# A change to a kernel

A Trainium2 kernel in raw Bass. Each change is traced through the code before it is run; then its result is given, and at the end why.

## The inputs

From the reference program:

~~~python
D_MODEL = 1024
BATCH = 1
SEQ = 256
DEPTH = 2
CHUNK = 64
N_A_LAYERS = max(1, DEPTH // 2)
N_B_LAYERS = DEPTH - N_A_LAYERS
GLA_HEADS = 4
GLA_DK = D_MODEL // 2 // GLA_HEADS
GLA_DV = D_MODEL // GLA_HEADS
GLA_GATE_RANK = 16
GLA_GATE_TAU = 16.0
GLA_HK = GLA_HEADS * GLA_DK
GLA_HV = GLA_HEADS * GLA_DV
GLA_IN = 2 * GLA_HK + 2 * GLA_HV + GLA_GATE_RANK
DIFF_HEADS = 8
DIFF_DH = D_MODEL // (2 * DIFF_HEADS)
DIFF_DV = 2 * DIFF_DH
DIFF_QK = DIFF_HEADS * DIFF_DH
Q_BLOCK = 128
REL_BUCKETS = 32
REL_MAX_DIST = 128
MOE_GROUPS = 4
MOE_EXPERTS_PER_GROUP = 4
MOE_EXPERTS = MOE_GROUPS * MOE_EXPERTS_PER_GROUP
MOE_TOPK = 2
MOE_FF = D_MODEL // 2
DEEPNORM_ALPHA = (2.0 * DEPTH) ** 0.25
DEEPNORM_BETA = (8.0 * DEPTH) ** -0.25
LN_EPS = 1e-5
NEG_INF = -1e30
D_CONV = 256
CONV_GROUPS = 4
CONV_WIDTH = 3
D_GMLP = 256
GMLP_HEADS = 4
GMLP_HEAD_DIM = D_GMLP // GMLP_HEADS
GMLP_CHUNK = 128
HEAD_DIM = 64
NSA_HEADS = 8
NSA_KV_HEADS = 2
NSA_GROUP = NSA_HEADS // NSA_KV_HEADS
def setup_inputs(seed=0):
    out = dict(first_inputs(seed))
    for name, value in second_inputs(seed + 1).items():
        if name != "x":
            out[name + "_2"] = value
    return out
def setup_inputs(seed=0):
    import zlib
    import numpy as np
    out = dict(_drawn_inputs(seed))
    spreads = {}
    factors = {'b_lam_k1': 8.0, 'b_lam_q2': 8.0, 'b_g_sub': 3.939, 'ck_b1_2': 2.935}
    for name, (base, spread) in spreads.items():
        noise = np.random.default_rng([zlib.crc32(name.encode()), seed]).standard_normal(out[name].shape)
        drawn = base * np.exp(spread * noise) if base else spread * noise
        out[name] = jnp.asarray(drawn.astype(out[name].dtype))
    for name, factor in factors.items():
        out[name] = (out[name] * factor).astype(out[name].dtype)
    return out
~~~

## The kernel

This version passes the check below. Parts that the changes do not touch are left out, as marked.

~~~python
import concourse.bass as bass
from concourse import mybir
from contextlib import ExitStack, contextmanager
import math
D = 1024
FF = 2816
CAP = 128
ALPHA = 4.0 ** 0.25
EPS = 1e-5
NEG = -1e30
C_ID, C_J, C_M, C_CAUS, C_VIS, C_TRI, C_OH, C_SEL, C_CADD, C_CMUL, C_I4, C_ONE = (
    0, 128, 256, 384, 512, 640, 768, 1152, 1154, 1186, 1218, 1222)
# ... lines 13 to 49 left out
    def then_inc(self, sem, by):
        return self
# ... lines 52 to 58 left out
    def wait_ge(self, sem, value):
        if self.e is not None and self.met.get(sem, 0) < value:
            self.met[sem] = value
            self.e.wait_ge(sem, value)
# ... lines 63 to 100 left out
def build(nc, A, cst_d, out):
# ... lines 102 to 106 left out
    AX = mybir.AxisListType
# ... lines 108 to 112 left out
    def at_(name, shape, dt, off):
        return nc.alloc_sbuf_tensor_at(name, shape, dt, offset=off)
# ... lines 115 to 118 left out
    NR, NS = 7, 4
# ... lines 120 to 127 left out
    gb_o = take(8192)
# ... lines 129 to 133 left out
    X = at_("X", [128, 2, 1024], f32, X_o)
# ... lines 135 to 141 left out
    gb = at_("gb", [128, 2, 1024], f32, gb_o)
    cst = at_("cst", [128, C_N], f32, cst_o)
    def small(name, shape, dt=f32):
        n = 4
        for s in shape[1:]:
            n *= s
        return at_(name, shape, dt, take(n))
# ... lines 149 to 159 stand in the diff
    st6 = small("st6", [128, 2, 2, 6])
    mv = small("mv", [128, 2, 2])
# ... lines 162 to 186 left out
    b1 = small("b1", [128, 2])
# ... lines 188 to 190 left out
    PS = [ctx.enter_context(nc.psum_tensor(f"ps{i}", [128, 512], f32)) for i in range(8)]
    def semaphore(name):
        return ctx.enter_context(nc.semaphore(name))
    unit_used = semaphore("unit_used")
    pe_done = semaphore("pe_done")
    act_done = semaphore("act_done")
    dve_done = semaphore("dve_done")
# ... lines 198 to 205 left out
    def tick(sem, *name, by=1):
        count[sem] = count.get(sem, 0) + by
        if name:
            point[name] = (sem, count[sem])
        return by
    def on(*name):
        return final.get(name, (None, 0)) if not final else final[name]
    def own(sem):
        return (sem, count.get(sem, 0))
    where, tenant, held, turn = {}, {}, set(), [0]
    def bank(pe, *name, hold=False):
        for _ in range(8):
            b = turn[0] % 8
            turn[0] += 1
            if b not in held:
                break
        else:
            raise RuntimeError("no bank")
        if b in tenant:
            pe.wait_ge(*on("free", *tenant[b]))
        tenant[b] = name
        where[name] = b
        if hold:
            held.add(b)
        return b
    def free(sem, *name):
        point[("free", *name)] = own(sem)
    units = []
    jobs = {}
    def plan(name, view, nk, n, per=None):
# ... lines 236 to 243 left out
        jobs[name] = js
# ... lines 245 to 251 left out
        jobs[name] = [len(units) + i for i in range(4)]
# ... lines 253 to 303 left out
    def groups(name, skew=False, hold=0):
# ... lines 305 to 316 left out
    def round_units(act, upto):
        while rounded[0] < min(upto + 1, NU):
# ... lines 319 to 321 left out
            if i >= NS:
                act.wait_ge(*on("used", i - NS))
            act.activation(Whi[:, i % NS, 0:m * n], raw[:, i % NR, 0:m * n], ACT.Copy).then_inc(
                w_rounded, tick(w_rounded, "rounded", i))
            rounded[0] += 1
    def rest_units(dve, upto):
        while rested[0] < min(upto + 1, NU):
            i = rested[0]
            _, m, n, _, _ = units[i]
            h = Whi[:, i % NS, 0:m * n]
            if i not in pool_units:
                dve.wait_ge(*on("rounded", i))
                dve.tensor_tensor(Wlo[:, i % NR, 0:m * n], raw[:, i % NR, 0:m * n], h.bitcast(f32),
                                  ALU.subtract).then_inc(w_rest, tick(w_rest, "rest", i))
            rested[0] += 1
    def rest_unit_pool(pool, i):
        if i < NU:
            _, m, n, _, _ = units[i]
            pool.wait_ge(*on("rounded", i))
            pool.tensor_tensor(Wlo[:, i % NR, 0:m * n], raw[:, i % NR, 0:m * n],
                               Whi[:, i % NS, 0:m * n].bitcast(f32),
                               ALU.subtract).then_inc(w_rest_pool, tick(w_rest_pool, "rest", i))
    def load_units(sp, a, b):
        for i in range(a, b):
            ap, m, n, _, _ = units[i]
            if i >= NR:
# ... lines 348 to 354 stand in the diff
        pe.wait_ge(*on("rest", i))
        for q in range(m):
            if q == at:
                what()
# ... lines 359 to 369 stand in the diff
        for z, group in enumerate(groups(name, skew, hold)):
            for t in range(nt):
                for i in group:
# ... lines 373 to 379 stand in the diff
    def product(name, t):
        return on("prod", jobs[name][-1], t)
    def job_act(act, name, evac, nt=2, skew=False, hold=0, after=False):
        gs_ = groups(name, skew, hold)
        for z, group in enumerate(gs_):
            round_units(act, group[-1])
            for t in range(nt):
# ... lines 387 to 390 left out
            ahead = not hold or z < len(gs_) - 1
            if ahead and not after:
                round_units(act, group[-1] + NS)
# ... lines 394 to 396 left out
    def job_dve(dve, name, evac, nt=2, skew=False, hold=0, after=False):
# ... lines 398 to 450 left out
    def turn_pe(pe, name, blocks):
# ... lines 452 to 454 left out
        x.then_inc(pe_done, tick(pe_done, *name))
    def turned(name, n):
        return PS[where[name]][:, 0:n * 128].rearrange("p (k n) -> p k n", n=128)
    def split_act(act, name, dst, src):
        act.wait_ge(*on(*name))
        act.activation(dst, src, ACT.Copy).then_inc(act_done, tick(act_done, "hi", *name))
    def split_dve(dve, name, dst, src, high):
        dve.wait_ge(*on("hi", *name))
        dve.tensor_tensor(dst, src, high.bitcast(f32), ALU.subtract).then_inc(
# ... lines 464 to 468 left out
    def x_in_act(act, t):
        act.wait_ge(*on("landed", f"x{t}"))
        for g in range(2):
            act.activation(XTh[cols(4 * g, 4, t)], xs[:, t, 4 * g:4 * g + 4, :], ACT.Copy).then_inc(
# ... lines 473 to 491 left out
    def x_ready(v):
        def ready(pe, k, t):
# ... lines 494 to 501 left out
    def bc(v, *dims):
        return bass.AP(v.tensor, v.offset, [list(v.ap[0]), *[list(d) for d in dims]])
# ... lines 504 to 575 left out
    def outer_pe(pe, v, name, ready, order=(0, 4), hold=3):
        js = jobs[name]
        bs = [[bank(pe, name, t, hf, hold=True) for t in range(2)] for hf in range(2)]
# ... lines 579 to 594 left out
    def outer_act(act, v, name, hold=3):
# ... lines 596 to 601 left out
    def outer_dve(dve, v, name, hold=3):
# ... lines 603 to 616 left out
    def ffn_pe(pe, a, l, v, split=True):
        ready = x_ready(v - 1)
        def turn(c):
# ... lines 620 to 625 left out
        for c in range(6):
            second = (lambda: second_pe(pe, v - 1)) if c == 0 else None
# ... lines 628 to 638 left out
    def ffn_act(act, a, l, v, split=True):
        def turn(c):
# ... lines 641 to 643 left out
        for c in range(6):
            n, name = CH[c][1] - CH[c][0], ("fgate", a, l, c)
            def gate(t, b):
# ... lines 647 to 666 left out
    def ffn_dve(dve, a, l, v, split=True):
        def turn(c):
# ... lines 669 to 730 left out
    def gla_pe(pe):
        ready = x_ready(0)
# ... lines 733 to 739 left out
        def q_turn():
            pe.wait_ge(*on("landed", "cst"))
            for g in range(2):
                b = bank(pe, "gqT", g)
                for h in range(2):
                    for t in range(2):
                        pe.wait_ge(*on("gq", t))
                        x = pe.transpose(PS[b][:, (h * 2 + t) * 128:(h * 2 + t + 1) * 128],
                                         gP[:, t, (2 * g + h) * 128:(2 * g + h + 1) * 128], cst[:, C_ID:C_ID + 128])
                x.then_inc(pe_done, tick(pe_done, "gqT", g))
# ... lines 750 to 797 left out
        def run(n, **k):
            return job_pe(pe, ("gla", n), xt_h, xt_l, ready, **k)
# ... lines 800 to 926 left out
    def gla_dve(dve):
# ... lines 928 to 983 left out
        def run(n):
            return job_dve(dve, ("gla", n), None, after=True)
# ... lines 986 to 1052 left out
        P = MAIN[l]
# ... lines 1054 to 1079 left out
    def route_pe(pe, l, v):
        b = bank(pe, "logits", l, hold=True)
        name, ready = ("gate", l, 0, 0), x_ready(v)
        js = jobs[name]
        bs = [bank(pe, name, t, hold=True) for t in range(2)]
        def logits(t):
            for g in range(2):
                pe.wait_ge(*on("lo", "xT", v, t, g))
            first = True
            for k in range(8):
                for a, w in ((XTh, rwh), (XTh, rwl), (XTl, rwh)):
                    x = pe.matmul(PS[b][:, 32 * t:32 * t + 20], a[:, k, t * 128:(t + 1) * 128], w[:, k, :],
                                  start=first, stop=(k == 7 and a is XTl))
                    first = False
            x.then_inc(pe_done, tick(pe_done, "logits_mm", l))
        def gate(u, t):
# ... lines 1096 to 1328 left out
    def moe_pool(pool, l, v):
        pool.wait_ge(*on("comb", l))
        for t in range(2):
            pool.tensor_scalar(Y[:, t, :], X[:, t, :], ALPHA, None, ALU.mult).then_inc(
                pool_done, tick(pool_done, "y0", l))
        overflow_pool(pool, l, pool.soon())
    def moe_pe(pe, l, v):
        P = MAIN[l]
# ... lines 1337 to 1341 left out
        for g in range(4):
            par = g % 2
            ps = slice(par * 128, par * 128 + 128)
            def xh(k, t):
                return XGh[g // 2][:, k, ps]
            def xl(k, t):
# ... lines 1348 to 1352 left out
            def ready(pe, k, t):
# ... lines 1354 to 1383 left out
    def moe_act(act, l, v):
        P = MAIN[l]
# ... lines 1386 to 1391 left out
        for g in range(4):
            for j in range(4):
                name = ("gate", l, g, j)
                def gate(t, b):
# ... lines 1396 to 1402 left out
            for hf in range(2):
                name = ("down", l, g, hf)
                def evac(t, b):
# ... lines 1406 to 1408 left out
                    act.activation(Ygh[:, hf * 512:hf * 512 + 512], PS[b][:, :], ACT.Copy).then_inc(
                        act_done, tick(act_done, P.name, "yg_hi", g, hf))
                for z in job_act(act, name, evac, 1, hold=int((g, hf) == (3, 1))):
# ... lines 1412 to 1420 left out
    def moe_dve(dve, l, v):
        P = MAIN[l]
# ... lines 1423 to 1431 stand in the diff
                def up(t, b):
                    up_dve(dve, P, g, j, b, (name, t), product(name, t))
                for z in job_dve(dve, ("gate", l, g, j), None, 1) if g + j else ():
                    if z == 0 and j > 0:
                        c = slice(4 * j - 4, 4 * j)
# ... lines 1437 to 1444 left out
            for hf in range(2):
                name = ("down", l, g, hf)
                def evac(t, b):
                    c = slice(hf * 512, hf * 512 + 512)
                    dve.wait_ge(*on(P.name, "yg_hi", g, hf))
                    dve.tensor_tensor(Ygl[:, c], PS[b][:, :], Ygh[:, c].bitcast(f32), ALU.subtract).then_inc(
# ... lines 1451 to 1492 left out
        P = OVER[l]
# ... lines 1494 to 1497 left out
        P = OVER[l]
# ... lines 1499 to 1509 left out
    def overflow_act(act, l, place):
        P = OVER[l]
        act.wait_ge(*on("flag", l))
        met = dict(act.met)
        with act.taken(flag[0:1, 0:1], f"over{l}_act", place):
            over_before(act, l, V_OF[l])
            for i, (name, v, k, nk) in enumerate(over_steps(l)):
# ... lines 1517 to 1523 left out
                act.activation(ohi[:, :], oraw[:, :], ACT.Copy).then_inc(P.act, tick(P.act, P.name, "ohi", i))
# ... lines 1525 to 1539 left out
        P = OVER[l]
# ... lines 1541 to 1569 left out
        P = OVER[l]
# ... lines 1571 to 1609 left out
        turn[0] = t0
    dT = at_("df_T", [128, 8, 256], f32, big_o)
    kz = at_("df_kz", [128, 2, 8, 256], f32, big_o + 8192)
# ... lines 1613 to 1645 left out
    def diff_pe(pe):
        ready = x_ready(2)
# ... lines 1648 to 1655 left out
        def scores(h):
            pe.wait_ge(*on("dTs", 3, h // 4))
            pe.wait_ge(*on("kz"))
            for t in range(2):
                kn = 128 * (t + 1)
# ... lines 1661 to 1726 left out
    def diff_act(act):
# ... lines 1728 to 1736 left out
        def part(m, j):
# ... lines 1738 to 1745 left out
            else:
                for odd in range(2):
                    ps = slice(64 * odd, 64 * odd + 64)
# ... lines 1749 to 1759 left out
        def exps(h):
            for t in range(2):
                kn = 128 * (t + 1)
# ... lines 1763 to 1828 left out
    def diff_dve(dve):
        def zeros():
            for odd in range(2):
                ps = slice(64 * (1 - odd), 64 * (1 - odd) + 64)
# ... lines 1833 to 1854 left out
        def scores(h):
            dve.wait_ge(*own(dve_done))
            for t in range(2):
                kn = 128 * (t + 1)
# ... lines 1859 to 1866 left out
        def weights(h):
            if h:
                dve.wait_ge(*on("flip", h - 1))
            for t in range(2):
                kn = 128 * (t + 1)
# ... lines 1872 to 1874 left out
                dve.tensor_scalar(dW[:, t, 0:kn], dS[:, t, 0, 0:kn], dsm[:, t, 0:1], None, ALU.mult).then_inc(
# ... lines 1876 to 1879 left out
                dve.scalar_tensor_tensor(dW[:, t, 0:kn], dS[:, t, 1, 0:kn], dsm[:, t, 1:2], dW[:, t, 0:kn],
                                         ALU.mult, ALU.add).then_inc(dve_done, tick(dve_done, "dW", h, t))
# ... lines 1882 to 1888 left out
        def tail_a(j):
            sv = dss[:, :, 4 * j:4 * j + 4]
            dve.tensor_scalar(sv, sv, 1.0 / 128, EPS, ALU.mult, ALU.add).then_inc(dve_done, tick(dve_done, "dss", j))
        def tail_b(j):
            sv = dss[:, :, 4 * j:4 * j + 4]
            dve.wait_ge(*on("drr", j))
            for t in range(2):
                o = Y[:, t, 512 * j:512 * j + 512].rearrange("p (h n) -> p h n", h=4)
                dve.tensor_tensor(o, o, bc(sv[:, t, 0:1], (1, 4), (0, 128)), ALU.mult).then_inc(
                    dve_done, tick(dve_done, "dO", j, t))
        def out_turn(j):
            for t in range(2):
                n, c = ("doT", j, t), cols(4 * j, 4, t)
                dve.wait_ge(*on("hi", *n))
                dve.scalar_tensor_tensor(XTl[c], turned(n, 4), gs[:, 0:1], XTh[c].bitcast(f32), ALU.mult,
                                         ALU.subtract).then_inc(dve_done, tick(dve_done, "lo", *n))
# ... lines 1905 to 1939 left out
        for z in outer_dve(dve, 3, ("df", "out"), hold=2):
# ... lines 1941 to 1946 left out
                out_turn(1)
    class Mixer:
# ... lines 1949 to 1956 stand in the diff
            self.peT = area("mx_peT", [128, 2, 16])
# ... lines 1958 to 1964 stand in the diff
            self.sm = area("mx_sm", [128, 2, 8])
# ... lines 1966 to 1971 stand in the diff
            self.w1 = (at_(f"mx_w1k{l}", [128, 16, 128], f32, B_o), at_(f"mx_w1v{l}", [128, 16, 128], f32, Y_o))
            self.S = [at_(f"mx_S{l}{i}", [128, 8, 256], f32, (B_o, Y_o)[i]) for i in range(2)]
# ... lines 1974 to 1978 left out
    def mixer_pool(pool, l, v):
        M = MX[l]
# ... lines 1981 to 1993 left out
        fetch(pool, "mx", cw[:, :, :], A["conv_w_2"][l])
        fetch(pool, "mx", gbs[:, :], A["gmlp_b_2"][l])
        fetch(pool, "mx", M.glg[:, 0, :], pbc(A["gmlp_ln_g_2"][l]))
        fetch(pool, "mx", M.glg[:, 1, :], pbc(A["gmlp_ln_b_2"][l]))
        point[("mx", l)] = point[("landed", "mx")]
# ... lines 1999 to 2003 left out
        pool.tensor_tensor(XTl[c], M.OT[:, 1], XTh[c].bitcast(f32), ALU.subtract).then_inc(
            pool_done, tick(pool_done, "lo", "mo", l, 1))
        pool.wait_ge(*on("lo", "mb", l, 1))
        load_gb(pool, v)
# ... lines 2008 to 2014 stand in the diff
                for g in range(2):
                    b = bank(pe, "window", l, i, g)
                    for t in range(2):
                        c = 768 + (2 * i + g) * 128
# ... lines 2019 to 2033 stand in the diff
                for q in range(2):
                    for t in range(2):
                        c = 1280 + (2 * g + q) * 128
                        pe.wait_ge(*on("mP", l, "q", t))
                        x = pe.transpose(PS[b][:, (q * 2 + t) * 128:(q * 2 + t + 1) * 128], P[:, t, c:c + 128],
                                         cst[:, C_ID:C_ID + 128])
                x.then_inc(pe_done, tick(pe_done, "qT", l, g))
        def keys_cmp():
            b = bank(pe, "kc", l)
            pe.wait_ge(*on("zeros", l))
            pe.wait_ge(*on("hgs", l, 0))
            pe.matmul(PS[b][:, 0:32], M.w2[:, 0:2, :].rearrange("p a d -> p (a d)"), M.hg[:, 0].rearrange("p g n -> p (g n)"),
                      start=True, stop=True).then_inc(pe_done, tick(pe_done, "kc", l))
            b = bank(pe, "vc", l)
            pe.wait_ge(*on("hgr", l))
            pe.matmul(PS[b][:, 0:64], M.hgr[:, :, :].rearrange("p r n -> p (r n)"), M.w2[:, 2, :],
                      start=True, stop=True).then_inc(pe_done, tick(pe_done, "vc", l))
        def k_turn():
            b = bank(pe, "kT", l)
            for i, c in enumerate((2048, 2304)):
                for t in range(2):
                    pe.wait_ge(*on("mP", l, ("kv", "kw")[i], t))
                    x = pe.transpose(PS[b][:, (i * 2 + t) * 128:(i * 2 + t + 1) * 128], P[:, t, c:c + 128],
                                     cst[:, C_ID:C_ID + 128])
# ... lines 2058 to 2069 stand in the diff
            pe.wait_ge(*on("mcw", l))
            for t in range(2):
                x = pe.transpose(PS[b][:, t * 128:(t + 1) * 128], M.Sc[:, t].rearrange("p h n -> p (h n)"),
                                 cst[:, C_ID:C_ID + 128])
            x.then_inc(pe_done, tick(pe_done, "wc", l))
# ... lines 2075 to 2090 stand in the diff
        def flip(i):
            g, t = ITEMS[i]
            u = i % 2
            nbl = 2 * (t + 1)
            for rr in heads(t):
# ... lines 2096 to 2102 left out
                x.then_inc(pe_done, tick(pe_done, "wt", l, i, rr))
        def values(i):
# ... lines 2105 to 2119 left out
            x.then_inc(pe_done, tick(pe_done, "mo", l, i))
# ... lines 2121 to 2127 left out
        def gmlp():
            for t in range(2):
                b = bank(pe, "gs", l, t)
                pe.wait_ge(*on("gwT", l))
                pe.wait_ge(*on("gn", l, t))
                for h in range(4):
                    x = pe.matmul(PS[b][:, h * 64:(h + 1) * 64], M.gwT[:, h, :], P[:, t, 1024 + h * 64:1088 + h * 64],
                                  start=True, stop=True)
                x.then_inc(pe_done, tick(pe_done, "gs", l, t))
        def conv():
            for i, c in enumerate((512, 256)):
# ... lines 2139 to 2144 left out
                x.then_inc(pe_done, tick(pe_done, "conv", l, i))
# ... lines 2146 to 2153 left out
            if k == 4:
                pe.wait_ge(*on("lo", "mo", l, t))
        def run(n, **k):
# ... lines 2157 to 2173 stand in the diff
            if z == 1:
                flip_cmp()
                turn_(1)
        for z in run("ca"):
            if z == 0:
# ... lines 2179 to 2188 stand in the diff
            if z == 0:
# ... lines 2190 to 2196 stand in the diff
            def f(t, b):
                act.wait_ge(*product(name, t))
                act.activation(P[:, t, c:c + w], PS[b][:, 0:w], func).then_inc(act_done, tick(act_done, "mP", l, n, t))
                if n == "kw":
# ... lines 2201 to 2204 left out
        def evac_q(t, b):
            dst = P[:, t, 1280:1792].rearrange("p (r g d) -> p g r d", r=4, g=2)
            src = PS[b][:, :].rearrange("p (g r d) -> p g r d", r=4, g=2)
            act.wait_ge(*product(("mx", l, "q"), t))
            for g in range(2):
# ... lines 2210 to 2248 stand in the diff
            act.activation(C, C, ACT.Exp).then_inc(act_done, tick(act_done, "mce", l))
        def flip_cmp():
            act.wait_ge(*on("wc", l))
            act.activation(M.wcT[:, :, :], turned(("wc", l), 2), ACT.Copy).then_inc(act_done, tick(act_done, "wcs", l))
            free(act_done, "wc", l)
        def exps(i):
            g, t = ITEMS[i]
            kn = 128 * (t + 1)
            u = i % 2
            for rr in heads(t):
                n = ("ms", l, i, rr)
                s = PS[where[n]][:, :].rearrange("p (r m n) -> p r m n", m=2, n=kn)
                act.wait_ge(*on("mmax", l, i, rr))
                for j, r in enumerate(rr):
                    for m in range(2):
                        act.activation(M.S[u][:, 2 * r + m, 0:kn], s[:, j, m, :], ACT.Exp,
                                       bias=M.nm[:, u, 2 * r + m:2 * r + m + 1],
# ... lines 2266 to 2268 left out
        def flip(i):
            g, t = ITEMS[i]
            for rr in heads(t)[1::2]:
# ... lines 2272 to 2274 left out
                act.activation(M.wT[:, r0:r0 + 4, :], turned(n, 4), ACT.Copy).then_inc(
# ... lines 2276 to 2279 left out
        def values(i):
            g, t = ITEMS[i]
            act.wait_ge(*on("mo", l, i))
            ps = slice(64 * g, 64 * g + 64)
            act.activation(M.OT[ps, t, :, :], turned(("mo", l, i), 4)[ps], ACT.Copy).then_inc(
# ... lines 2285 to 2293 left out
        def split_o(t):
            c = cols(4, 4, t)
            act.wait_ge(*on("mos", l, 2 + t))
            act.wait_ge(*on("used", jobs["mx", l, "cb"][-1]))
            act.activation(XTh[c], M.OT[:, t], ACT.Copy).then_inc(act_done, tick(act_done, "hi", "mo", l, t))
        def split_y():
            act.wait_ge(*on("yc", l))
            act.activation(XTh[:, 0:2, :], M.yc[:, :, :], ACT.Copy).then_inc(act_done, tick(act_done, "hi", "my", l))
# ... lines 2302 to 2304 left out
        def run(n, ev, **k):
            return job_act(act, ("mx", l, n), ev, after=True, **k)
        for z in run("kv", evac("kv", 1792), skew=True):
# ... lines 2308 to 2321 stand in the diff
            if z == 1:
                flip_cmp()
                turn_(1)
        for z in run("ca", evac("ca", 0)):
# ... lines 2326 to 2329 left out
        for z in run("cb", evac("cb", 512)):
# ... lines 2331 to 2335 left out
        for z in outer_act(act, v, ("mx", l, "out")):
            if z == 0:
                split_y()
                split_b()
    def mixer_dve(dve, l, v):
# ... lines 2341 to 2349 stand in the diff
            for t in range(2):
                s = P[:, t, 1792:2048]
                src = bc(s, (64, 4), (0, 2), (1, 64))
# ... lines 2353 to 2355 left out
        def windows():
            dve.wait_ge(*on("pein", l))
            for i in range(2):
                for g in range(2):
                    b = where[("window", l, i, g)]
                    dve.wait_ge(*on("window", l, i, g))
                    for l2 in range(2):
                        ps = slice(64 * l2, 64 * l2 + 64)
                        src = bc(PS[b][ps, l2:l2 + 1], (2, 16), (16, 15))
                        pb = bc(M.peT[ps, i, :], (1, 16), (0, 15))
                        dve.tensor_tensor(M.kpe[ps, i, :, g, :], src, pb, ALU.add).then_inc(
                            dve_done, tick(dve_done, "kpe", l))
                    free(dve_done, "window", l, i, g)
        def prep_gw():
# ... lines 2370 to 2376 stand in the diff
                              bc(cst[:, C_OWN:C_OWN + 1], (1, 8), (0, 2), (0, 64)), ALU.mult).then_inc(
                dve_done, tick(dve_done, "vcs", l))
            free(dve_done, "vc", l)
        def scores_cmp():
            C = M.Sc[:, :, :, 0:15]
# ... lines 2382 to 2390 stand in the diff
            dve.tensor_tensor(C, C, bc(M.cn[:, 0:1], (8, 2), (1, 8), (0, 15)), ALU.add).then_inc(
                dve_done, tick(dve_done, "mcd", l))
        def weights_cmp():
            C = M.Sc[:, :, :, 0:15]
            dve.wait_ge(*on("mce", l))
            dve.tensor_reduce(M.cn[:, :], C, AX.X, ALU.add).then_inc(dve_done, tick(dve_done))
            dve.tensor_tensor(C, C, bc(cst[:, C_CMUL:C_CMUL + 1], (16, 2), (0, 8), (1, 15)), ALU.mult).then_inc(
# ... lines 2398 to 2400 left out
            for t in range(2):
                dve.wait_ge(*on("gl", l, t))
                dve.wait_ge(*own(dve_done))
                s8 = bc(M.cn[:, 8 * t:8 * t + 1], (2, 4), (1, 2))
                dve.tensor_tensor(s8, s8, bc(M.gl[:, t, 0:1], (3, 4), (12, 2)), ALU.mult).then_inc(
                    dve_done, tick(dve_done))
            dve.wait_ge(*own(dve_done))
            dve.tensor_tensor(C, C, bc(M.cn[:, 0:1], (8, 2), (1, 8), (0, 15)), ALU.mult).then_inc(
                dve_done, tick(dve_done, "mcw", l))
        def scores(i):
            g, t = ITEMS[i]
            kn = 128 * (t + 1)
            u = i % 2
            for rr in heads(t):
                n, c, nh = ("ms", l, i, rr), 2 * rr[0], len(rr)
                dve.wait_ge(*on(*n))
                dve.tensor_reduce(M.nm[:, u, c:c + 2 * nh], PS[where[n]][:, :].rearrange("p (a n) -> p a n", n=kn),
                                  AX.X, ALU.max, negate=True).then_inc(dve_done, tick(dve_done, "mmax", l, i, rr))
        def weights(i):
            g, t = ITEMS[i]
            kn = 128 * (t + 1)
# ... lines 2422 to 2451 left out
        def gmlp_norm():
            for t in range(2):
                s = P[:, t, 1024:1280]
                dve.wait_ge(*on("mP", l, "uv", t))
# ... lines 2456 to 2459 left out
                dve.tensor_scalar(rs[:, t, 0:1], mv[:, t, 1:2], EPS, None, ALU.add).then_inc(
                    dve_done, tick(dve_done, "gvar", l))
            for t in range(2):
                s = P[:, t, 1024:1280]
                dve.wait_ge(*on("mx", l))
                dve.scalar_tensor_tensor(s, s, mv[:, t, 0:1], M.glg[:, 0, :], ALU.subtract, ALU.mult).then_inc(
# ... lines 2466 to 2468 left out
                dve.scalar_tensor_tensor(s, s, rs[:, t, 1:2], M.glg[:, 1, :], ALU.mult, ALU.add).then_inc(
                    dve_done, tick(dve_done, "gn", l, t))
        def gmlp():
            for t in range(2):
                b = where[("gs", l, t)]
                dve.wait_ge(*on("gs", l, t))
                for h in range(4):
                    u = P[:, t, 768 + h * 64:832 + h * 64]
                    dve.scalar_tensor_tensor(u, PS[b][:, h * 64:(h + 1) * 64], gbs[:, h:h + 1], u, ALU.add,
                                             ALU.mult).then_inc(dve_done, tick(dve_done, "yb", l, t))
                free(dve_done, "gs", l, t)
# ... lines 2480 to 2484 left out
        def conv():
# ... lines 2486 to 2490 left out
            for j in range(2):
# ... lines 2492 to 2494 left out
                for i in (1, 2):
                    dve.wait_ge(*own(dve_done))
                    dve.scalar_tensor_tensor(M.yc[:, j, :], M.zc[:, j, i:i + 256], cw[:, j, i:i + 1], M.yc[:, j, :],
                                             ALU.mult, ALU.add).then_inc(dve_done, tick(dve_done))
# ... lines 2499 to 2505 left out
        def split_y():
            dve.wait_ge(*on("hi", "my", l))
            dve.tensor_tensor(XTl[:, 0:2, :], M.yc[:, :, :], XTh[:, 0:2, :].bitcast(f32), ALU.subtract).then_inc(
# ... lines 2509 to 2513 left out
        def run(n, **k):
            return job_dve(dve, ("mx", l, n), None, after=True, **k)
        for z in run("kv", skew=True):
            if z == -0.5:
                second_dve(dve, v - 1)
# ... lines 2519 to 2532 stand in the diff
                weights_cmp()
                weights(0)
            if z == 1:
                turn_(1)
        for z in run("ca"):
            if z == 0:
                turn_(2)
# ... lines 2540 to 2546 stand in the diff
        conv_in()
        c = cols(4, 4, 0)
# ... lines 2549 to 2554 stand in the diff
                split_y()
                split_b()
    def sync_program(sp):
# ... lines 2558 to 2563 left out
        fetch(sp, "x", X[:, :, :], A["x"][0].rearrange("(t p) n -> p t n", p=128))
        load_units(sp, 12, NU)
        for t in range(2):
            sp.wait_ge(*on("x", 10, t))
            fetch(sp, "out", out[0, t * 128:(t + 1) * 128, :], X[:, t, :])
# ... lines 2569 to 2628 left out
    turn[0] = rounded[0] = rested[0] = 0
# ... lines 2630 to 2683 left out
~~~

## The check

Each version is built for the chip and then run in the instruction-level simulator with its race detector on. The run must end, and the outputs must be finite and agree with the reference within bounds. A version can fail by a data race, a semaphore race, a deadlock, NaN or inf, wrong values, a read of memory that it has not written, or a refusal by the build. The simulator fills memory that was never written with NaN and refuses most reads of bytes that still belong to an earlier tile.

## Change 1, to the kernel above

~~~diff
--- before.py
+++ after.py
@@ -149,11 +149,11 @@
     class Area:
         def __init__(self, suffix=""):
             self.o, self.suffix = big_o, suffix
-        def __call__(self, name, shape):
+        def __call__(self, name, shape, dt=f32):
             n = 4
             for s in shape[1:]:
                 n *= s
-            r = at_(f"{name}{self.suffix}", shape, f32, self.o)
+            r = at_(f"{name}{self.suffix}", shape, dt, self.o)
             self.o += (n + 31) // 32 * 32
             assert self.o <= big_o + BIG, (name, self.o - big_o)
             return r
@@ -348,7 +348,7 @@
                 sp.wait_ge(*on("used", i - NR))
             sp.dma_start(raw[:, i % NR, 0:m * n].rearrange("p (t n) -> p t n", n=n), ap).then_inc(
                 w_landed[i % NR], tick(w_landed[i % NR], "landed", i, by=16))
-    def use_unit(pe, i, t, b, xh, xl, ready, first, end, at=None, what=None):
+    def use_unit(pe, i, t, b, xh, xl, ready, first, end, at=None, what=None, each=None):
         _, m, n, k0, _ = units[i]
         h, l = halves(i)
         o = PS[b][:, 0:n]
@@ -359,11 +359,17 @@
             k = k0 + q
             ready(pe, k, t)
             pe.matmul(o, xh(k, t), h[:, q, :], start=k == first, stop=False)
+            if each:
+                each(3 * q)
             pe.matmul(o, xh(k, t), l[:, q, :], start=False, stop=False)
+            if each:
+                each(3 * q + 1)
+                if q < m - 1:
+                    each(3 * q + 2)
             x = pe.matmul(o, xl(k, t), h[:, q, :], start=False, stop=k == end)
         x.then_inc(unit_used, tick(unit_used, "used", i))
         point[("prod", i, t)] = point[("used", i)]
-    def job_pe(pe, name, xh, xl, ready, nt=2, skew=False, hold=0, second=None, turn=None):
+    def job_pe(pe, name, xh, xl, ready, nt=2, skew=False, hold=0, second=None, turn=None, each=None):
         bs = [bank(pe, name, t, hold=True) for t in range(nt)]
         nk = units[jobs[name][0]][4]
         last = jobs[name][-1]
@@ -373,7 +379,8 @@
                     if turn and t == nt - 1 and i == last:
                         turn()
                     here = second and z == 0 and t == 0 and i == group[-1]
-                    use_unit(pe, i, t, bs[t], xh, xl, ready, 0, nk - 1, 3 * units[i][1] // 4 if here else None, second)
+                    use_unit(pe, i, t, bs[t], xh, xl, ready, 0, nk - 1, 3 * units[i][1] // 4 if here else None, second,
+                             each[z, t] if each and (z, t) in each else None)
             if group[-1] == last:
                 held.difference_update(bs)
             yield z
@@ -1423,9 +1430,9 @@
         place = dve.soon()
         route_dve(dve, l, v)
         gather_two_dve(dve, l, 0)
-        rest_units(dve, jobs["gate", l, 0, 0][1] + NS)
         for g in range(2, 4):
             place_dve(dve, P, g, rank, gm)
+        rest_units(dve, jobs["gate", l, 0, 0][1] + NS)
         for g in range(4):
             for j in range(4):
                 name = ("up", l, g, j)
@@ -1949,8 +1956,8 @@
         def __init__(self, l):
             area = Area(l)
             self.P = area("mx_P", [128, 2, 2560])
-            self.qT = area("mx_qT", [128, 4, 256])
-            self.kz = area("mx_kz", [128, 2, 2, 256])
+            self.kh = area("mx_kh", [128, 2, 2, 256], f32r)
+            self.kl = area("mx_kl", [128, 2, 256], f32r)
             self.kpe = area("mx_kpe", [128, 2, 16, 2, 15])
             self.gwT = area("mx_gw", [128, 4, 128])
             self.glg = area("mx_glg", [128, 2, 256])
@@ -1958,7 +1965,7 @@
             self.w2 = area("mx_w2", [128, 3, 64])
             self.hg = area("mx_hg", [128, 2, 2, 16])
             self.hgr = area("mx_hgr", [128, 4, 32])
-            self.kcz = area("mx_kcz", [128, 2, 16])
+            self.kc = area("mx_kc", [128, 2, 16, 2], f32r)
             self.vcz = area("mx_vcz", [128, 8, 128])
             self.gl = area("mx_gl", [128, 2, 24])
             self.nm = area("mx_nm", [128, 2, 8])
@@ -1966,6 +1973,7 @@
             self.cn = area("mx_cn", [128, 16])
             self.Sc = area("mx_Sc", [128, 2, 8, 16])
             self.wcT = area("mx_wcT", [128, 2, 128])
+            self.qs = at_(f"mx_qs{l}", [128, 2, 4, 256], f32r, gb_o)
             self.zc = at_(f"mx_zc{l}", [128, 2, 258], f32, gb_o + 2048)
             self.yc = at_(f"mx_yc{l}", [128, 2, 256], f32, gb_o + 2048 + 2080)
             self.wT = at_(f"mx_wT{l}", [128, 16, 128], f32, sh_o)
@@ -2008,7 +2016,7 @@
         norm_pool(pool, v)
     def mixer_pe(pe, l, v):
         M = MX[l]
-        P, qT, kz = M.P, M.qT, M.kz
+        P = M.P
         ready = x_ready(v - 1)
         def windows():
             for i in range(2):
@@ -2019,15 +2027,19 @@
                         pe.wait_ge(*on("twice", l, t))
                         x = pe.transpose(PS[b][:, t * 128:(t + 1) * 128], P[:, t, c:c + 128], cst[:, C_ID:C_ID + 128])
                     x.then_inc(pe_done, tick(pe_done, "window", l, i, g))
-        def hidden_cmp():
-            pe.wait_ge(*on("kpe", l))
-            for i in range(2):
-                b = bank(pe, "hg", l, i)
-                pe.wait_ge(*on("mx", l))
-                for lh in range(16):
+        def hidden_cmp(i):
+            def some(n):
+                if n == 0:
+                    bank(pe, "hg", l, i)
+                    pe.wait_ge(*on("kpe", l))
+                    pe.wait_ge(*on("mx", l))
+                b = where["hg", l, i]
+                for lh in range(16 * n // 11, 16 * (n + 1) // 11):
                     x = pe.matmul(PS[b][:, 0:30], M.w1[i][:, lh, :], M.kpe[:, i, lh].rearrange("p g n -> p (g n)"),
                                   start=lh == 0, stop=lh == 15)
-                x.then_inc(pe_done, tick(pe_done, "hg", l, i))
+                if n == 10:
+                    x.then_inc(pe_done, tick(pe_done, "hg", l, i))
+            return some
         def q_turn():
             for g in range(2):
                 b = bank(pe, "qT", l, g)
@@ -2058,12 +2070,14 @@
             x.then_inc(pe_done, tick(pe_done, "kT", l))
         def scores_cmp():
             b = bank(pe, "mc", l)
-            pe.wait_ge(*on("qTs", l, 1))
-            pe.wait_ge(*on("kcs", l))
+            pe.wait_ge(*on("qTl", l, 1))
+            pe.wait_ge(*on("kcl", l))
             for t in range(2):
                 for r in range(4):
-                    x = pe.matmul(PS[b][:, 128 * t + 32 * r:128 * t + 32 * r + 32], qT[:, r, t * 128:(t + 1) * 128],
-                                  M.kcz[:, :, :].rearrange("p g n -> p (g n)"), start=True, stop=True)
+                    for g in range(2):
+                        c = 256 * t + 64 * r + 32 * g
+                        x = pe.matmul(PS[b][:, c:c + 32], M.qs[:, g, r, t * 128:(t + 1) * 128],
+                                      M.kc[:, g].rearrange("p n a -> p (n a)"), start=True, stop=True)
             x.then_inc(pe_done, tick(pe_done, "mc", l))
         def flip_cmp():
             b = bank(pe, "wc", l)
@@ -2075,16 +2089,18 @@
         def scores(i):
             g, t = ITEMS[i]
             kn = 128 * (t + 1)
-            pe.wait_ge(*on("qTs", l, 1))
+            ps = slice(64 * g, 64 * g + 64)
+            pe.wait_ge(*on("qTl", l, 1))
             pe.wait_ge(*on("kTs", l))
-            pe.wait_ge(*on("zeros", l))
+            pe.wait_ge(*on("kTl", l))
             pe.wait_ge(*on("mask"))
             for rr in heads(t):
                 b = bank(pe, "ms", l, i, rr)
                 s = PS[b][:, :].rearrange("p (a n) -> p a n", n=kn)
                 for j, r in enumerate(rr):
-                    pe.matmul(s[:, 2 * j:2 * j + 2, :], qT[:, r, t * 128:(t + 1) * 128], kz[:, g, :, 0:kn],
-                              start=j == 0, stop=False)
+                    c = slice(t * 128, t * 128 + 128)
+                    pe.matmul(s[:, 2 * j:2 * j + 2, :], M.qs[:, g, r, c], M.kh[:, g, :, 0:kn], start=j == 0, stop=False)
+                    pe.matmul(s[:, 2 * j:2 * j + 2, :], M.qs[ps, g, r, c], M.kl[ps, :, 0:kn], start=False, stop=False)
                 x = pe.matmul(s[:, :, kn - 128:kn], idr[:, :], bc(mkr[:, 0:1], (0, 2 * len(rr)), (1, 128)),
                               start=False, stop=True)
                 x.then_inc(pe_done, tick(pe_done, "ms", l, i, rr))
@@ -2157,17 +2173,13 @@
             return job_pe(pe, ("mx", l, n), xt_h, xt_l, ready, **k)
         for z in run("kv", skew=True, second=lambda: second_pe(pe, v - 1)):
             pass
-        for z in run("q"):
-            if z == 0:
-                windows()
-            if z == 1:
-                hidden_cmp()
-        for z in run("kw"):
+        for z in run("q", second=windows, each={(1, 1): hidden_cmp(0)}):
+            pass
+        for z in run("kw", each={(0, 0): hidden_cmp(1)}):
             if z == 0:
                 q_turn()
                 keys_cmp()
-        k_turn()
-        for z in run("uv"):
+        for z in run("uv", second=k_turn):
             if z == 0:
                 scores_cmp()
                 turn_(0)
@@ -2179,10 +2191,10 @@
                 turn_(2)
             if z == 1:
                 turn_(3)
-                gmlp()
         for z in run("cb"):
             if z == 0:
                 turn_(4)
+        gmlp()
         turn_(5)
         conv()
         for z in outer_pe(pe, v, ("mx", l, "out"), o_ready, (4, 0)):
@@ -2190,7 +2202,7 @@
                 split_b()
     def mixer_act(act, l, v):
         M = MX[l]
-        P, qT, kz = M.P, M.qT, M.kz
+        P = M.P
         def evac(n, c, func=ACT.Copy):
             name = ("mx", l, n)
             w = min(units[jobs[name][0]][2], 2560 - c)
@@ -2210,39 +2222,37 @@
                 act.activation(dst[:, g], src[:, g], ACT.Copy, scale=0.125).then_inc(
                     act_done, tick(act_done, "mP", l, "q", t))
             free(act_done, ("mx", l, "q"), t)
-        def hidden_cmp():
-            for i in range(2):
-                act.wait_ge(*on("zeros", l))
-                act.wait_ge(*on("mx", l))
-                act.wait_ge(*on("hg", l, i))
-                act.activation(M.hg[:, i, :, 0:15], PS[where[("hg", l, i)]][:, 0:30].rearrange("p (g n) -> p g n", g=2),
-                               ACT.Gelu_apprx_tanh,
-                               bias=b1[:, i:i + 1]).then_inc(act_done, tick(act_done, "hgs", l, i))
-                free(act_done, "hg", l, i)
+        def hidden_cmp(i):
+            act.wait_ge(*on("zeros", l))
+            act.wait_ge(*on("mx", l))
+            act.wait_ge(*on("hg", l, i))
+            act.activation(M.hg[:, i, :, 0:15], PS[where[("hg", l, i)]][:, 0:30].rearrange("p (g n) -> p g n", g=2),
+                           ACT.Gelu_apprx_tanh,
+                           bias=b1[:, i:i + 1]).then_inc(act_done, tick(act_done, "hgs", l, i))
+            free(act_done, "hg", l, i)
+        def hidden_rows():
             act.wait_ge(*own(act_done))
             act.activation(M.hgr[:, :, :], bc(M.hg[:, 1, 0, 0:1], (0, 4), (1, 32)), ACT.Copy).then_inc(
                 act_done, tick(act_done, "hgr", l))
         def q_turn():
-            for g in range(2):
-                act.wait_ge(*on("qT", l, g))
-                act.activation(qT[:, 2 * g:2 * g + 2, :],
-                               PS[where[("qT", l, g)]][:, :].rearrange("p (h n) -> p h n", n=256),
-                               ACT.Copy).then_inc(act_done, tick(act_done, "qTs", l, g))
-                free(act_done, "qT", l, g)
+            for i in range(2):
+                act.wait_ge(*on("qT", l, i))
+                for g in range(2):
+                    ps = slice(64 * g, 64 * g + 64)
+                    act.activation(M.qs[ps, g, 2 * i:2 * i + 2, :],
+                                   PS[where[("qT", l, i)]][ps, :].rearrange("p (h n) -> p h n", n=256),
+                                   ACT.Copy).then_inc(act_done, tick(act_done, "qTs", l, i, g))
         def keys_cmp():
             act.wait_ge(*on("kc", l))
-            for g in range(2):
-                ps = slice(64 * g, 64 * g + 64)
-                act.activation(M.kcz[ps, g, :], PS[where[("kc", l)]][ps, 16 * g:16 * g + 16], ACT.Copy).then_inc(
-                    act_done, tick(act_done, "kcs", l))
-            free(act_done, "kc", l)
+            act.activation(M.kc[:, :, :, 0], PS[where[("kc", l)]][:, 0:32].rearrange("p (g n) -> p g n", g=2),
+                           ACT.Copy).then_inc(act_done, tick(act_done, "kcs", l))
         def k_turn():
             act.wait_ge(*on("kT", l))
-            for g in range(2):
-                ps = slice(64 * g, 64 * g + 64)
-                act.activation(kz[ps, g], PS[where[("kT", l)]][ps, :].rearrange("p (h n) -> p h n", n=256),
-                               ACT.Copy).then_inc(act_done, tick(act_done, "kTs", l))
-            free(act_done, "kT", l)
+            for other in range(2):
+                for g in range(2):
+                    ps, to = slice(64 * g, 64 * g + 64), 64 * (g ^ other)
+                    act.activation(M.kh[to:to + 64, g], PS[where[("kT", l)]][ps, :].rearrange("p (h n) -> p h n", n=256),
+                                   ACT.Copy).then_inc(act_done, tick(act_done, *(("kTs", l) if other else ("kTo", l, g))))
         def exp_cmp():
             C = M.Sc[:, :, :, 0:15]
             act.wait_ge(*on("mcd", l))
@@ -2308,14 +2318,17 @@
             if z == -0.5:
                 second_act(act, v - 1)
         for z in run("q", evac_q):
-            if z == 1:
-                hidden_cmp()
+            pass
+        hidden_cmp(0)
         for z in run("kw", evac("kw", 2304)):
             if z == 0:
+                hidden_cmp(1)
+                hidden_rows()
                 q_turn()
                 keys_cmp()
-        k_turn()
         for z in run("uv", evac("uv", 768, ACT.Gelu_apprx_tanh)):
+            if z == -0.5:
+                k_turn()
             if z == 0:
                 exp_cmp()
                 turn_(0)
@@ -2341,9 +2354,6 @@
         M = MX[l]
         P = M.P
         def zeros():
-            for g in range(2):
-                dve.memset(M.kz[64 * (1 - g):64 * (1 - g) + 64, g], 0.0).then_inc(dve_done, tick(dve_done))
-            dve.memset(M.kcz[:, :, :], 0.0).then_inc(dve_done, tick(dve_done))
             dve.memset(M.hg[:, :, :, 15:16], 0.0).then_inc(dve_done, tick(dve_done))
             dve.memset(M.Sc[:, :, :, 15:16], 0.0).then_inc(dve_done, tick(dve_done, "zeros", l))
         def twice():
@@ -2370,7 +2380,29 @@
             dve.wait_ge(*on("mx", l))
             dve.tensor_tensor(M.gwT[:, :, :], M.gwT[:, :, :], bc(cst[:, C_TRI:C_TRI + 1], (0, 4), (1, 128)),
                               ALU.mult).then_inc(dve_done, tick(dve_done, "gwT", l))
+        def q_turn():
+            for i in range(2):
+                for g in range(2):
+                    ps, to = slice(64 * g, 64 * g + 64), slice(64 - 64 * g, 128 - 64 * g)
+                    c = slice(2 * i, 2 * i + 2)
+                    dve.wait_ge(*on("qTs", l, i, g))
+                    dve.tensor_tensor(M.qs[to, g, c, :], PS[where[("qT", l, i)]][ps, :].rearrange("p (h n) -> p h n", n=256),
+                                      M.qs[ps, g, c, :].bitcast(f32), ALU.subtract).then_inc(
+                        dve_done, tick(dve_done, "qTl", l, i))
+                free(dve_done, "qT", l, i)
+        def k_turn():
+            for g in range(2):
+                ps = slice(64 * g, 64 * g + 64)
+                dve.wait_ge(*on("kTo", l, g))
+                dve.tensor_tensor(M.kl[ps], PS[where[("kT", l)]][ps, :].rearrange("p (h n) -> p h n", n=256),
+                                  M.kh[ps, g].bitcast(f32), ALU.subtract).then_inc(dve_done, tick(dve_done, "kTl", l))
+            dve.wait_ge(*on("kTs", l))
+            free(dve_done, "kT", l)
         def keys_cmp():
+            dve.wait_ge(*on("kcs", l))
+            dve.tensor_tensor(M.kc[:, :, :, 1], PS[where[("kc", l)]][:, 0:32].rearrange("p (g n) -> p g n", g=2),
+                              M.kc[:, :, :, 0].bitcast(f32), ALU.subtract).then_inc(dve_done, tick(dve_done, "kcl", l))
+            free(dve_done, "kc", l)
             b = where[("vc", l)]
             dve.wait_ge(*on("vc", l))
             dve.tensor_tensor(M.vcz[:, :, :].rearrange("p h (a d) -> p h a d", a=2), bc(PS[b][:, 0:1], (0, 8), (0, 2), (1, 64)),
@@ -2382,9 +2414,11 @@
             mk = bc(cst[:, C_CADD:C_CADD + 1], (16, 2), (0, 8), (1, 15))
             b = where[("mc", l)]
             dve.wait_ge(*on("mc", l))
-            dve.tensor_tensor(C, bc(PS[b][:, 0:1], (128, 2), (16, 8), (1, 15)), mk, ALU.add).then_inc(
-                dve_done, tick(dve_done))
+            dve.tensor_reduce(bc(M.Sc[:, 0, 0, 0:1], (16, 16), (1, 15)), bc(PS[b][:, 0:1], (32, 16), (2, 15), (1, 2)),
+                              AX.X, ALU.add).then_inc(dve_done, tick(dve_done))
             free(dve_done, "mc", l)
+            dve.wait_ge(*own(dve_done))
+            dve.tensor_tensor(C, C, mk, ALU.add).then_inc(dve_done, tick(dve_done))
             dve.wait_ge(*own(dve_done))
             dve.tensor_reduce(M.cn[:, :], C, AX.X, ALU.max, negate=True).then_inc(dve_done, tick(dve_done))
             dve.wait_ge(*own(dve_done))
@@ -2519,14 +2553,17 @@
         twice()
         zeros()
         for z in run("q"):
-            if z == 0:
+            if z == -0.5:
                 windows()
             if z == 1:
                 prep_gw()
         for z in run("kw"):
             if z == 0:
+                q_turn()
                 keys_cmp()
         for z in run("uv"):
+            if z == -0.5:
+                k_turn()
             if z == 0:
                 scores_cmp()
                 scores(0)
@@ -2540,7 +2577,6 @@
                 gmlp_norm()
             if z == 1:
                 turn_(3)
-                gmlp()
         for z in run("cb"):
             if z == 0:
                 turn_(4)
@@ -2549,6 +2585,7 @@
         dve.wait_ge(*on("hi", "mo", l, 0))
         dve.tensor_tensor(XTl[c], M.OT[:, 0], XTh[c].bitcast(f32), ALU.subtract).then_inc(
             dve_done, tick(dve_done, "lo", "mo", l, 0))
+        gmlp()
         conv()
         for z in outer_dve(dve, v, ("mx", l, "out")):
             if z == 0:
~~~

### Trace

**1. Hunks in order.**
- `Area.__call__` gains `dt`.
- `use_unit` and `job_pe` gain `each`, a callback run between the matmuls of a unit.
- `moe_dve`: `rest_units` moves behind `place_dve` for g = 2, 3.
- `Mixer`: `qT`, `kz`, `kcz` become `qs` (at `gb_o`), `kh`, `kl`, `kc`, all f32r.
- PE: `hidden_cmp(i)` is sliced in 11 parts, `mc` grows to 512 columns, `scores` gets a K=64 matmul, `windows` and `k_turn` become `second`, and `gmlp` moves after `cb`.
- ACT: `hidden_cmp` is split, `q_turn`, `keys_cmp` and `k_turn` are rewritten.
- DVE: memsets are removed, `q_turn`, `k_turn` and a `kc` residual are added, `scores_cmp` reduces pairs, `gmlp` moves.

**2. Space.** Old `qT` 4096 + `kz` 4096 + `kcz` 128 = 8320 bytes. New `kh` 4096 + `kl` 2048 + `kc` 256 = 6400. The area shrinks by 1920. `qs` is 2·4·256·4 = 8192 bytes, exactly `take(8192)`.

**3. Slices of `hidden_cmp`.** With m = 4 the calls are n = 0,1,2 … 9,10. The `q < m - 1` test drops n = 11. Ranges `16*n//11`: n=0 gives lh 0, n=1 gives 1, n=5 gives 7, n=10 gives 14 and 15. All 16 appear once, with start at 0, stop at 15, and the increment at n = 10. A different m, or two units in the group, would break this; `plan` and `groups` are left out. For `q` (n=512, nk=8) two groups z=0,1 match one four-step unit each. For `kw` the split cannot be read.

**4. Do the other matmuls between slices disturb the `hg` sum?** The job's banks are taken with `hold=True`, and `hg` takes a bank outside `held`. Matmuls in different banks do not clear each other's bits. No other `bank` call falls between n = 0 and n = 10.

**5. Order in `q`.** PE runs `windows` in z=0, t=0 before its last quarter. DVE answers at z == -0.5, the same pairing as `second_pe` / `second_dve` in `kv`. Whether `job_dve` yields -0.5 without `skew` is left out. PE waits `kpe` in (1,1), after `windows` on both sides. ACT `hidden_cmp(0)` follows the `q` evacuation, and `hidden_cmp(1)` waits `hg` 1 at `kw` z=0, issued by PE in (0,0). No cycle appears.

**6. Values of `qs`.** ACT writes `M.qs[ps, g, 2i:2i+2]` with the rounded query. DVE writes the residual to `M.qs[to, g, c]`, with `to` = 64..127 for g=0 and 0..63 for g=1. Four (i,g) trips fill both halves of all 8 planes. Both DVE inputs start at `ps`, and only one is in PSUM. PE waits `qTl` i=1, which counts all four DVE subtractions, each behind its `qTs`. No zero fill is needed any more, so the removed memsets leave nothing unwritten.

**7. Values of `kc` and `mc`.** PE forms `kc` from `M.w2[:, 0:2]`, and the old code took the 64-row half g for head g, so both halves appear to hold the key map; the loads of `w2` are left out. `kc[:, g, n, 0]` is the rounded key, `[..., 1]` the residual. The products give (q_hi+q_lo)·k_hi and (q_hi+q_lo)·k_lo. Columns `256t+64r+32g+2n+a` end at 511. The reduce reads steps (32,16), (2,15), (1,2): index 8t+2r+g, n, a. That matches `Sc` with step 16. The result is added to `mk` after a wait on `own(dve_done)`. `mc` is freed after its only reader.

**8. Values of `scores`.** `kh[to:to+64, g]` with to = 64·(g^other): g=0 gives 0 then 64, g=1 gives 64 then 0, so each plane holds its key in both halves. `kl[ps]` is that head's residual. `qs[ps]`·`kl[ps]` supplies q_hi·k_lo, and only q_lo·k_lo is dropped. Start is at j = 0 only; j = 1 finds clear bits and overwrites. The K=64 matmul starts at partition 0 or 64, legal tile positions. It shares a bank with K=128 matmuls; the Trainium skill's PSUM page reports collisions for different row tiles of one tiling mode. Within an item the half-row tile is fixed by g, so two different half-row tiles never meet in that bank.

**9. Is the `kT` bank freed too soon?** DVE `k_turn` does `dve.wait_ge(*on("kTs", l))` and then `free(dve_done, "kT", l)`. The recorded point is the last subtraction, which waited only on `kTo` g=1. ACT's two `other=1` reads may still run when that count is met. So the free alone does not cover ACT. After `kT`, PE takes one new bank for `mc`, not the `kT` bank. `scores` then opens with `pe.wait_ge(*on("kTs", l))`. That count covers ACT's last read. The body of `turn_` is left out, but reaching the `kT` bank again needs a round of bank turns, and item 0's scores come first. The missing cover is supplied by that wait.

**10. Two readers of `kT` at once.** After `kTo` g=0, DVE reads partitions 0..63 while ACT reads 64..127, different quadrants. ACT then reads 0..63 again for `other=1`, and DVE's g=0 read may still run; g=1 is alike. Nothing orders these. The Trainium skill's PSUM page counts ScalarE read with VectorE read on one bank × quadrant as a collision on silicon. No byte is altered by either, so a detector of conflicting accesses has only a bank rule to apply. This stays an open risk. `q_turn` avoids it: DVE half g follows ACT half g, and ACT moves to the other half or bank.

**11. `qs` against `gb`, `zc`, `yc`.** `qs` covers `zc` (2048..4111) and `yc` (4128..6175). DVE `conv_in` comes after all `scores`, whose `ms` waits prove PE's `qs` reads finished. `load_gb` waits `lo mb`, later still. The first write of `qs` follows `kv` and `q`, which need the transposed normalised X; the last readers of `gb` are left out, as are tenants of its first 2048 bytes.

**12. `gmlp` moved.** PE emits `gs` before `turn_(5)` and `conv`; DVE reads it after `conv_in`. PE's conv would wait for DVE's `gmlp` if its bank had tenant `gs`. Two `gs` banks, the few of `turn_(5)` and the conv banks probably stay within one round of eight. `split_b` comes after `gmlp` on DVE.

**13. `k_turn` as `second`.** PE needs `mP kw`, which ACT evacuates before `uv`. ACT and DVE take `kT` at -0.5, before PE's next group. `kTl` precedes `scores(0)`.

**14. `moe_dve`.** The rests go later only; a deadlock needs `place_dve` to wait on PE work using those units. Its body is left out, and its printed arguments `rank, gm` suggest none.

**15. Weighing.** No certain fault is found. The riskiest new access is ACT's second read of `kT`, closed against overwriting by `pe.wait_ge(*on("kTs", l))`. The read-read overlap and the `gb` bytes remain. The forecast is a pass, with a race as the main alternative.

Verdict before the run: it passes the check (chance of passing: 69 in 100).

### Result

The version failed with a data race.

~~~text
PsumBankConflict: PSUM bank conflict (core 0): DVE READ(ps5) and the earlier Activation READ(ps5) both use PSUM bank 5, partitions 0-31, and nothing orders them: the earlier instruction is Activation instruction #592 and engine DVE is only synchronized with Activation instructions through #590.
Prior Instruction I-3673 : ACT Activation out=[dt.float32r@mx_kh0_132_set+65536:[[1024, 64], [1, 512]]] in=[dt.float32@ps5_set:[[512, 64], [1, 512]], 0, 1, 0] func=ActivationFunctionType.Copy  update:S[act_done]++1
Current Instruction I-6818 : DVE TensorTensor wait:S[act_done]>=319 out=[dt.float32r@mx_kl0_133_set:[[512, 64], [1, 512]]] in=[dt.float32@ps5_set:[[512, 64], [1, 512]], dt.float32@mx_kh0_132_set:[[1024, 64], [1, 512]]] op=AluOpType.subtract  update:S[dve_done]++1
~~~

## Trying a fix

Step 10 found this: ps5 is the `kT` bank, I-6818 the g=0 subtraction waiting `act_done` 319 (`kTo`, Activation #590), and I-3673, #592, the `other=1`, g=0 copy to partition 64. Both subtractions need `kTs`, the count of the last copy; `q_turn` and `keys_cmp` lack this slip.

~~~diff
--- before.py
+++ after.py
@@ -2394,5 +2394,5 @@
             for g in range(2):
                 ps = slice(64 * g, 64 * g + 64)
-                dve.wait_ge(*on("kTo", l, g))
+                dve.wait_ge(*on("kTs", l))
                 dve.tensor_tensor(M.kl[ps], PS[where[("kT", l)]][ps, :].rearrange("p (h n) -> p h n", n=256),
                                   M.kh[ps, g].bitcast(f32), ALU.subtract).then_inc(dve_done, tick(dve_done, "kTl", l))
~~~

Both subtractions now come after all four Activation reads of `kT`, so the recorded free covers Activation too; the later `kTs` wait is already met. Counts and space stay as they were. Activation's `k_turn` needs only `kT` from PE, so the longer wait closes no printed cycle. What remains is what this fault may have hidden: the 64-row matmuls in `scores`, the bytes of `qs` over `gb`, and the moved `gmlp`. A pass is likelier. Chance of passing: 80 in 100.

The patched version passed the check.

The run confirms the cure in the simulator; the patched version was not run on a chip. "Both subtractions need `kTs`" asks slightly too much: the g=0 subtraction needs only Activation's second read of its own half, so it waits for one copy more than needed. Of the overlaps given up, that of a subtraction with the second copy of its own half was the fault itself; the others lay in different quadrants and were allowed. DVE's later `kTs` wait is now redundant.

## Why change 1 failed

Two engines may not use one PSUM bank and quadrant at once, even when both only read; the message applies this rule and the Trainium skill's PSUM page states it. Before the change, ACT alone read `kT` after PE, and `free` was recorded on `act_done`.

A chip would be harmed when the reads overlap: error 1004 and wrong data in the readers.

The trace in hindsight. Step 10 wrote "Nothing orders these", then left the pair as "an open risk" because "No byte is altered by either". The skill rule cited in the same step covers reads against reads. That rule and the two loops showed the collision before the run; that the check reports two reads is shown only by the message, but the rule should have turned the forecast towards a failure.

Step 15 was therefore false in "No certain fault is found", and so was its forecast of a pass. It listed the read-read overlap as remaining but weighed it too lightly: the wait by PE on `kTs` protects the bank's next tenant, not DVE against ACT.

Step 9 is right that in the failing version the free's recorded `dve_done` count does not cover ACT's second reads. In the patched version the recorded subtraction itself follows `kTs`, so that gap is closed too.

To carry over. When a second engine starts using a PSUM bank, list every access by the first engine, later repeats included, and require an order between any two accesses of the two engines to one bank and quadrant, even between two reads. A wait that an engine makes after its own reads does not put those reads behind the other engine's.
